# A change to a kernel

A Trainium2 kernel in raw Bass. Each change is traced through the code before it is run; then its result is given, and at the end why.

## The inputs

From the reference program:

~~~python
D_MODEL = 1024
BATCH = 1
SEQ = 256
DEPTH = 2
GRID_W = 64
HEAD_DIM = 128
ATTN_WIDTH = D_MODEL
N_HEADS = ATTN_WIDTH // HEAD_DIM
N_KV_HEADS = 2
GROUP = N_HEADS // N_KV_HEADS
KV_WIDTH = N_KV_HEADS * HEAD_DIM
Q_BLOCK = 128
ROPE_THETA = 10000.0
ROPE_HALF = HEAD_DIM // 2
POOL_WINDOWS = (2, 4, 8, 16)
N_POOL_GROUPS = 4
POOL_WIDTH = D_MODEL // 2
POOL_GROUP_DIM = POOL_WIDTH // N_POOL_GROUPS
IN_COLS = ATTN_WIDTH + 2 * KV_WIDTH + POOL_WIDTH + 2 * D_MODEL
N_PEER_HEADS = 8
PEER_QUERY_DIM = 512
SUBKEY_DIM = PEER_QUERY_DIM // 2
N_KEYS = 128
N_EXPERTS = N_KEYS * N_KEYS
PEER_TOPK = 16
TOKEN_BLOCK = 128
N_ADA = 6
EPS = 1e-6
CTX_LEN = 256
N_HEADS_2 = 16
HEAD_DIM_2 = D_MODEL // N_HEADS_2
D_FF = 2816
N_MIXERS = 2
NA_KH_MAX = 8
NA_KW = 16
NA_QC = 16
NA_KBW = 2 * NA_KW
CONV_W = 3
ROPE_BASE = 10000.0
N_MOD = 9
N_NA_LAYERS = (DEPTH + N_MIXERS - 1) // N_MIXERS
N_CONV_LAYERS = DEPTH // N_MIXERS
DN_ALPHA = (2.0 * DEPTH) ** 0.25
LN_EPS = 1e-6
def setup_inputs(seed=0):
    out = dict(first_inputs(seed))
    for name, value in second_inputs(seed + 1).items():
        if name != "x":
            out[name + "_2"] = value
    return out
def setup_inputs(seed=0):
    import zlib
    import numpy as np
    out = dict(_drawn_inputs(seed))
    spreads = {}
    factors = {'ada_b': 3.935,
     'norm_mix_w': 3.745,
     'q_norm_w': 8.0,
     'k_norm_w': 8.0,
     'pool_scale': 4.09,
     'norm_ffn_w': 2.795,
     'ctx_2': 200.0,
     'ada_b_2': 4.44,
     'na_rpb_2': 64.0,
     'c_ctx_2': 8.0}
    for name, (base, spread) in spreads.items():
        noise = np.random.default_rng([zlib.crc32(name.encode()), seed]).standard_normal(out[name].shape)
        drawn = base * np.exp(spread * noise) if base else spread * noise
        out[name] = jnp.asarray(drawn.astype(out[name].dtype))
    for name, factor in factors.items():
        out[name] = (out[name] * factor).astype(out[name].dtype)
    return out
~~~

## The kernel

This version passes the check below. Parts that the changes do not touch are left out, as marked.

~~~python
from collections import namedtuple
import numpy as np
import concourse.bass as bass
from concourse import mybir
from concourse.alu_op_type import AluOpType as ALU
F32 = mybir.dt.float32
F32R = mybir.dt.float32r
U32 = mybir.dt.uint32
ACT = mybir.ActivationFunctionType
AX = mybir.AxisListType
P = 128
D = 1024
KT = D // P
T = 256
TT = T // P
DEPTH = 2
GRID_W = 64
# ... lines 18 to 22 left out
PEER_HEADS, TOPK, KEYS = 8, 16, 128
LISTS = 2 * PEER_HEADS
QK_HEADS = HEADS + KV_HEADS
HEADS2, HEAD_DIM2 = 16, 64
FF_TILES = 22
ROWS = T // GRID_W
NA_KW = 16
RPB_H, RPB_W = 15, 31
ALPHA = (2.0 * DEPTH) ** 0.25
# ... lines 32 to 38 left out
UNIT = 1024
HALF = UNIT // 2
# ... lines 41 to 43 left out
    def put(stage, units, name, columns):
        assert len(units) == len(columns), (stage, len(units), len(columns))
        for k, column in zip(units, columns):
            out[stage, k] = (name, column)
# ... lines 48 to 72 left out
def plan():
# ... lines 74 to 76 left out
    def add(name, units, split, groups=0, source=None, skip=0):
# ... lines 78 to 87 left out
    for l in range(DEPTH):
# ... lines 89 to 96 left out
        add(f"expert_v.{l}", KEYS, True)
    add("ffn.0.0", 3 * FF_TILES, True, FF_TILES)
# ... lines 99 to 109 stand in the diff
    for name, units in (("fold1.0", 48), ("fold1.1", 48), ("fold2", 72 * DEPTH)):
        fold_at[name] = placed
# ... lines 112 to 127 left out
    place = {unit: q for q, unit in enumerate(order)}
# ... lines 129 to 144 left out
def operands_made():
# ... lines 146 to 151 left out
    out, n = {}, 0
    for name, tiles_ in order:
# ... lines 154 to 159 stand in the diff
        out[name] = (at, n)
        at += n
# ... lines 162 to 165 left out
    at, out = 0, {}
# ... lines 167 to 176 left out
class Seen:
    def __init__(self):
        self.at = {}
# ... lines 180 to 186 stand in the diff
    col_at, n_cols = column_places()
    tab_at, _ = table_places()
    def sb(name, shape, dt=F32):
        return ctx.enter_context(nc.sbuf_tensor(name, shape, dt))
    def sem(name):
        return ctx.enter_context(nc.semaphore(name))
    X = sb("X", [P, KT, T])
    XHL = sb("XHL", [P, KT, 2, T], F32R)
    XH, XL = XHL[:, :, 0, :], XHL[:, :, 1, :]
    raw = sb("raw", [P, 4, UNIT])
    wh = sb("wh", [P, 4, HALF], F32R)
    wl = sb("wl", [P, 4, HALF], F32R)
# ... lines 199 to 203 left out
    AH = nc.alloc_sbuf_tensor_at("AH", [P, 2, T], F32R, offset=side_at + 4 * 6 * T)
    AL = nc.alloc_sbuf_tensor_at("AL", [P, 2, T], F32R, offset=side_at + 4 * 8 * T)
# ... lines 206 to 214 left out
    arena = sb("arena", [P, T * KEYS])
# ... lines 216 to 218 left out
    ident = sb("ident", [P, P])
# ... lines 220 to 222 left out
    eps = sb("eps", [P, 1])
# ... lines 224 to 226 left out
        at = 72 * DEPTH if side else 72 * l
        return mod2[:, at + a:at + b]
    scale = sb("scale", [P, KT])
    coef = sb("coef", [P, 2, KT])
    view_coef = sb("view_coef", [P, 2, KT])
    routed = sb("routed", [P, 3, T])
# ... lines 233 to 238 stand in the diff
    def tiles(at, n, w=T):
        return arena[:, at:at + n * w].rearrange("p (n w) -> p n w", w=w)
    def spread(view, n):
        return view.unsqueeze(1).broadcast_to([P, n, view.shape[-1]])
    def column(name, k=0, n=1):
        at = col_at[name][0]
        return cols[:, at + k:at + k + n]
    gates = arena[:, :].rearrange("p (t j) -> p t j", j=KEYS)
    PROJ, SQ, QW, ROT, ROPED, RMS = 0, 8192, 10752, 13312, 15872, 18432
# ... lines 248 to 251 left out
    MODUL, ATTNO, MERGED = 12288, 8192, 14336
# ... lines 253 to 261 left out
    QT, KTL, KTC, TMP, VNAT = 16384, 18432, 22528, 26624, 28672
# ... lines 263 to 268 stand in the diff
    pool_pair = (in_arena("pool_h", [P, POOL_GROUPS, T], POOLX, F32R)[:, :, :],
# ... lines 270 to 281 left out
    c_experts = tiles(SUMS + D, 2, D // 2)
    unread_experts, unread_ffn = tiles(SUMS, 2, D // 2), tiles(QT, 2, D // 2)
# ... lines 284 to 289 stand in the diff
    halves_free = sem("halves_free")
    raw_used = sem("raw_used")
    group_free = sem("group_free")
# ... lines 293 to 296 left out
    stored = sem("stored")
# ... lines 298 to 309 left out
    stat_ready = sem("stat_ready")
    rms_ready = sem("rms_ready")
    m_ready = sem("m_ready")
    xh_ready = sem("xh_ready")
    xl_ready = sem("xl_ready")
    centred = sem("centred")
# ... lines 316 to 318 left out
    dve_step = sem("dve_step")
    act_step = sem("act_step")
    space_free = sem("space_free")
    x_done = sem("x_done")
# ... lines 323 to 360 left out
    evacuated = sem("evacuated")
# ... lines 362 to 365 left out
    view_ready = sem("view_ready")
    head_inverse = sem("head_inverse")
# ... lines 368 to 373 stand in the diff
    BATCHES = T // BATCH
    block = ctx.enter_context(nc.Block())
# ... lines 376 to 379 left out
    CTX_FROM = 103
    def ctx_tile_at(j, late):
        k, rest = divmod(j - late - CTX_FROM, 3)
# ... lines 383 to 385 left out
    def sum_closed(engine, st, half):
        engine.wait_ge(halves_free, SLOTS + 2 * (st.s + st.units - 1) + half + 1)
    @block.sync
    def _(sp):
        seen = Seen()
# ... lines 391 to 428 left out
        for st in stages.values():
# ... lines 430 to 444 left out
            if rounds > 0:
                per = 8 if st.split else 4
                with sp.Fori(0, rounds) as i:
                    for b in range(4):
                        q = st.q + 4 + b
                        s, v = released(q - 4)
                        sp.wait_ge(s, v + per * i)
# ... lines 452 to 454 left out
            for k in range(4 + 4 * max(rounds, 0), st.units):
# ... lines 456 to 465 stand in the diff
        pool.dma_start(cols[:, :], columns).then_inc(prepared, 16)
        pool.dma_start(ident[:, :], tables[:, tab_at["ident"][0]:tab_at["ident"][0] + P]).then_inc(prepared, 16)
        pool.dma_start(iota[:, :], tables[:, tab_at["iota"][0]:tab_at["iota"][0] + P]).then_inc(prepared, 16)
        pool.memset(mean_d[:, :], 1.0 / D).then_inc(constants_set, 1)
        pool.memset(eps[:, :], EPS).then_inc(constants_set, 1)
# ... lines 471 to 509 left out
        pool.dma_start(c_ffn, c_spill[0, :, :].rearrange("p (n w) -> p n w", w=D // 2)).then_inc(ffn_c_loaded, 16)
        pool.wait_ge(space_free, DEPTH)
        pool.dma_start(tiles(CTX, KT), ctx_in).then_inc(tables_loaded, 16)
        pool.dma_start(A(TAB2, 4 * T + P + GRID_W), tables[:, at2:at2 + 4 * T + P + GRID_W]).then_inc(tables_loaded, 16)
        for qb in range(TT):
            for r2 in range(2):
                row = 2 * qb + r2
                dst = arena[64 * r2:64 * r2 + 64, BIAS + qb * HEADS2 * T:BIAS + (qb + 1) * HEADS2 * T]
                pool.dma_start(dst.rearrange("p (h r) -> p h r", h=HEADS2),
# ... lines 519 to 531 stand in the diff
        steps = Steps()
        raws = {}
        def hi(st, k, i=0, per=0):
# ... lines 535 to 542 left out
        def group_done(st, k, i=0, per=0):
            act.wait_ge(halves_free, SLOTS + 2 * (st.s + k + 1) + 2 * per * i)
        def product(st, evacuate=None, a=0, b=None, then=None, opened=False, both=False):
# ... lines 546 to 551 left out
            def step(k, i, per):
                hi(st, k + 1, i, per)
                take(k, i, per)
# ... lines 555 to 578 left out
        def to_arena(at, func=ACT.Copy, scale=1.0):
            def evacuate(k, bank, released):
                act.activation(arena[:, bass.ds(at + k * T, T)], bank[:, 0:T], func, scale=scale)\
                   .then_inc(group_free, 1)
            return evacuate
        def pairs(st, nin, func, hooks=None, then=None, opened=False):
# ... lines 585 to 639 left out
        def operand(ks, source, shift=None, pair=first_pair):
            for k in ks:
                act.wait_ge(m_ready, seen("m_ready"))
                if shift is None:
                    act.activation(pair[0][:, k, :], source[:, k, :], ACT.Copy).then_inc(xh_ready, 1)
                else:
                    act.activation(pair[0][:, k, :], source[:, k, :], ACT.Identity, bias=shift(k)).then_inc(xh_ready, 1)
        def squares(view, sq, semaphore, name):
            for k in range(KT):
                if name is not None:
                    act.wait_ge(semaphore, seen(name))
                act.activation(A(sq + k * T, T), view[:, k, :], ACT.Square).then_inc(squares_ready, 1)
# ... lines 652 to 654 left out
        def take_table(func):
            act.activation(small[:, UNREAD:UNREAD + 1], eps[:, 0:1], func)
        def token_root(bank, func, dst, updates=0):
            if updates:
                act.wait_ge(view_ready, 1 + KT * updates)
            root(bank[:, 0:T], dst)
            take_table(func)
        def copy_sum(st):
            for half in range(2):
                sum_closed(act, st, half)
                act.activation(token_sums[:, 0, HALF * half:HALF * (half + 1)], banks[half][:, :],
                               ACT.Copy).then_inc(sum_copied[0], 1)
# ... lines 667 to 670 left out
        rms = A(RMS, T)
        modul = tiles(MODUL, KT)
# ... lines 673 to 805 left out
        ctx_tiles, modul, rms = tiles(CTX, KT), tiles(TMP, KT), A(RMS2, T)
        def shift_of(l, base, side):
            return lambda k: second_mod(l, base + k, base + k + 1, side)
        shift = lambda k: coef[:, 1, k:k + 1]
        def stream_root(bank, updates):
# ... lines 811 to 821 stand in the diff
            hooks[6 + n] = lambda n=n: operand((2 * n, 2 * n + 1), modul, shift_of(0, 0, 0), second_pair)
        pairs(stages["ffn.0.0"], 2, ACT.Silu, hooks, then=stages["ffn.0.0.x"], opened=True)
        def context_squares():
            seen("stat_ready")
            squares(ctx_tiles, ZSQ, centred, "centred")
        hooks = {-1: lambda: copy_sum(stages["ffn.0.0"]), 1: context_squares, 4: lambda: stream_root(banks[7][:, 0:T], 1)}
# ... lines 828 to 836 left out
        st = stages["kv_ctx"]
# ... lines 838 to 850 left out
        product(st, None, 15, 16, then=stages["qkv"])
        values(st, 2)
        st = stages["qkv"]
        product(st, to_arena(QT), 0, 16)
        product(st, None, 16, 24, then=stages["na_o"])
        values(st, 0)
        before = DEPTH * HEADS
# ... lines 858 to 871 left out
        for n in range(HEADS2):
            for i in range(2):
# ... lines 874 to 876 left out
                act.activation(A(PT2 + (n % 2) * 1024 + i * 512, 512), banks[2 + i][:, :],
                               ACT.Copy).then_inc(pt_copied, 1)
            if n + 2 < HEADS2:
                exps2(n + 2)
# ... lines 881 to 911 stand in the diff
        steps = Steps()
        tt_op = dve.tensor_tensor
        MUL, ADD, SUB = ALU.mult, ALU.add, ALU.subtract
        def step(ins):
            ins.then_inc(dve_step, steps.one())
        def settle():
            dve.wait_ge(dve_step, steps.n)
        def lo(st, k, i=0, per=0):
            s, q = st.s + k, place[st.name, k]
            for half in range(2):
                n = 2 * s + half
                dve.wait_ge(hi_ready, n + 1 + 2 * per * i)
                tt_op(wl[:, n % 4, :], raw[:, q % 4, HALF * half:HALF * (half + 1)], wh[:, n % 4, :].bitcast(F32),
                      SUB).then_inc(lo_ready, 1)
            if (st.name, k) in fold_after:
                fold(st.name, *fold_after[st.name, k])
# ... lines 928 to 946 left out
        def group_done(st, k, i=0, per=0):
            dve.wait_ge(halves_free, SLOTS + 2 * (st.s + k + 1) + 2 * per * i)
        def product(st, evacuate=None, a=0, b=None, then=None, opened=False):
# ... lines 950 to 981 left out
        def residual(factors):
            def evacuate(k, bank):
                dve.scalar_tensor_tensor(X[:, bass.ds(k, 1), :], bank[:, 0:T].unsqueeze(1), factors(k),
                                         X[:, bass.ds(k, 1), :], MUL, ADD).then_inc(group_free, 1)
            return evacuate
        def pairs(st, nin, combine, hooks=None, then=None, opened=False):
# ... lines 988 to 1054 left out
        def rest(ks, source, shift=None, pair=first_pair):
            for k in ks:
                dve.wait_ge(xh_ready, seen("xh_ready"))
                high = pair[0][:, k, :].bitcast(F32)
                if shift is None:
                    tt_op(pair[1][:, k, :], source[:, k, :], high, SUB).then_inc(xl_ready, 1)
                else:
                    dve.scalar_tensor_tensor(pair[1][:, k, :], source[:, k, :], shift(k), high, ADD,
                                             SUB).then_inc(xl_ready, 1)
        def scaled(ks, src, dst, factor, over=None):
# ... lines 1065 to 1070 left out
        def operand(src, dst, factor, shift, over=None, pair=first_pair):
            scaled((0, 1), src, dst, factor, over)
            for k in range(KT):
                rest((k,), dst, shift, pair)
                if k + 2 < KT:
                    scaled((k + 2,), src, dst, factor, over)
        def invert(rms):
            dve.wait_ge(rms_ready, seen("rms_ready"))
            step(dve.reciprocal(rms, rms))
            settle()
# ... lines 1081 to 1086 left out
        def add_bias(l, which, a, b, sides=1):
# ... lines 1088 to 1109 left out
        def modulation(l, base, n, side):
            return second_mod(l, base + 8 * n, base + 8 * (n + 1), side)
        def operand_coefficients(l, base, side, weight, bias=None):
# ... lines 1113 to 1125 left out
        X_ = X[:, :, :]
# ... lines 1127 to 1411 left out
            def gated(j, i=0, more=0):
                dve.wait_ge(h_loaded[j % 4], 16 * (KEYS // 4 * l + j // 4 + 1) + 16 * i)
                tt_op(AP_[:, j % 2, :].unsqueeze(2), HV[:, j % 4, :].unsqueeze(2),
                      gates[:, :, bass.ds(j + more, 1)], MUL).then_inc(gate_done, 1)
# ... lines 1416 to 1460 left out
        ctx_tiles, modul, rms = tiles(CTX, KT), tiles(TMP, KT), A(RMS2, T)
        factor, shift = (lambda k: coef[:, 0, k:k + 1]), (lambda k: coef[:, 1, k:k + 1])
        def stream_coefficients(weight, bias=None):
            step(dve.tensor_scalar(view_coef[:, 0, :], column(weight, 0, KT), ALPHA, None, MUL))
            if bias is None:
                dve.memset(view_coef[:, 1, :], 0.0).then_inc(view_coef_ready, 1)
            else:
                dve.tensor_scalar(view_coef[:, 1, :], column(bias, 0, KT), ALPHA, None, MUL)\
                    .then_inc(view_coef_ready, 1)
            settle()
# ... lines 1471 to 1476 stand in the diff
                tt_op(view[:, k, :], view[:, k, :], banks[6][:, 0:T], SUB).then_inc(centred, 1)
            seen("stat_ready")
        def update_view(ks):
            for k in ks:
                dve.scalar_tensor_tensor(X[:, k, :], X[:, k, :], view_coef[:, 0, k:k + 1], rms, MUL, MUL)\
                   .then_inc(view_step, 1)
        def ffn_combine(j, i, body, bank):
# ... lines 1484 to 1502 left out
        hooks = {-1: last_experts, 5: first_coefficients}
# ... lines 1504 to 1509 left out
        hooks[15] = context_gate
# ... lines 1511 to 1514 left out
        factor_of_sum = lambda k: scale[:, k:k + 1]
# ... lines 1516 to 1522 left out
        hooks = {-1: context_sum, 0: lambda: centre(ctx_tiles), 5: context_inverse, 6: context_normed}
# ... lines 1524 to 1533 left out
        st = stages["kv_ctx"]
        product(st, None, 0, 1)
        dve.wait_ge(view_ready, 1 + KT)
        stream_sum(stages["ffn.0.0.x"], factor_of_sum, X_, evacuated)
        product(st, None, 1, 3)
# ... lines 1539 to 1545 stand in the diff
            piece()
            product(st, None, n, n + 1, then=stages["qkv"])
        st = stages["qkv"]
# ... lines 1549 to 1567 left out
        before = DEPTH * HEADS
# ... lines 1569 to 1592 left out
        for n in range(HEADS2):
# ... lines 1594 to 1596 left out
                maxes2(n + 3)
# ... lines 1598 to 1645 stand in the diff
        def convolve(k):
            dve.wait_ge(group_free, 2 + st.g + 16 + k + 1)
# ... lines 1648 to 1655 left out
            tt_op(modul[:, k, :], conv[:, k, :], b_gate[:, k, :], MUL).then_inc(m_ready, 1)
# ... lines 1657 to 1676 stand in the diff
        acts = [0]
        pe.sem_inc(halves_free, SLOTS)
        pe.sem_inc(onehots_free, 2)
        pe.sem_inc(group_free, 2)
# ... lines 1681 to 1733 left out
        def product(st, a=0, b=None, pair=first_pair, opened=False, merged=False):
# ... lines 1735 to 1764 left out
        def outer(st, k, i, per, moving_h, moving_l, first, final):
            for half in range(2):
                n = 2 * (st.s + k) + half
                pe.wait_ge(lo_ready, n + 1 + 2 * per * i)
                for kk in range(4):
                    o = 4 * half + kk
# ... lines 1771 to 1777 stand in the diff
                for tt in range(TT):
                    out = banks[2 * tt + half][:, :]
                    high, low = AH[:, j, tt * P:(tt + 1) * P], AL[:, j, tt * P:(tt + 1) * P]
# ... lines 1781 to 1786 stand in the diff
                kt = k - (st.units - KT)
                for half in range(2):
                    n = 2 * (st.s + k) + half
                    pe.wait_ge(lo_ready, n + 1)
                    for tt in range(TT):
                        out, at = banks[2 * tt + half][:, :], slice(tt * P, (tt + 1) * P)
                        high, low = pair[0][:, kt, at], pair[1][:, kt, at]
# ... lines 1794 to 1797 left out
        def pairs(st, nin, hooks=None, pair=first_pair, before_acc=None, opened=False):
# ... lines 1799 to 1803 left out
            def first(j, i, body):
                g = st.g + j + 1
                pe.wait_ge(group_free, g + 1 + body * i)
                for c in range(nin):
# ... lines 1808 to 1810 left out
                    else:
# ... lines 1812 to 1818 stand in the diff
                    opening(st, [banks[4 + st.g % 2][:, c * T:(c + 1) * T] for c in range(2)], pair, True)
# ... lines 1820 to 1854 left out
        def column_mean(view, bank, semaphore, name):
            for k in range(KT):
                pe.wait_ge(semaphore, seen(name))
                last = pe.matmul(bank[:, 0:T], mean_d[:, :], view[:, k, :], start=k == 0, stop=k == KT - 1)
            last.then_inc(stat_ready, 1)
        def keep_busy(n, bank):
            for _ in range(n):
                pe.matmul(bank[:, 0:P], mean_d[:, :], mean_d[:, :], start=True, stop=True)
        def mean_square(sq, bank):
            column_mean(tiles(sq, KT), bank, squares_ready, "squares_ready")
# ... lines 1865 to 2028 left out
        ctx_tiles, X_ = tiles(CTX, KT), X[:, :, :]
# ... lines 2030 to 2035 left out
            column_mean(ctx_tiles, banks[6], evacuated, "evacuated")
# ... lines 2037 to 2039 left out
        st = stages["kv_ctx"]
# ... lines 2041 to 2051 left out
        st = stages["qkv"]
# ... lines 2053 to 2069 left out
        before = DEPTH * HEADS
# ... lines 2071 to 2113 left out
        for n in range(HEADS2):
            if n + 3 < HEADS2:
                scores2(n + 3)
# ... lines 2117 to 2143 stand in the diff
    def put(name, value):
        a, w = at[name]
        out[:, a:a + w] = value
# ... lines 2147 to 2153 left out
        half = d // (2 * quarter)
# ... lines 2155 to 2172 left out
    first = np.clip(qc - NA_KW // 2, 0, GRID_W - NA_KW)
# ... lines 2174 to 2176 left out
def tile_units(w):
    n = w.shape[1] // P
    return w.reshape(KT, P, n, P).transpose(2, 1, 0, 3).reshape(n, P, UNIT)
def column_units(w):
    return w.reshape(D, -1, P).transpose(1, 2, 0)
def fill_stream(i):
    stages, _, _, _, _, fold_at, placed = plan()
    stream = np.empty((placed, P, UNIT), np.float32)
    def put(name, units):
        at = stages[name].source
        stream[at:at + len(units)] = units
    for l in range(DEPTH):
# ... lines 2189 to 2199 left out
        for k in range(2):
# ... lines 2201 to 2203 left out
            first = np.where(f == 0, 0, 3 * f - 1)
# ... lines 2205 to 2208 left out
    for l in range(DEPTH):
        stream[fold_at[f"fold1.{l}"]:fold_at[f"fold1.{l}"] + 48] = column_units(i["ada_w"][l])
        stream[fold_at["fold2"] + 72 * l:fold_at["fold2"] + 72 * (l + 1)] = column_units(i["ada_w_2"][l])
# ... lines 2212 to 2220 stand in the diff
    out = np.empty((P, n), np.float32)
    def put(name, v):
        a, w = at[name]
        out[:, a:a + w] = np.asarray(v).reshape(w, P).T
# ... lines 2225 to 2247 left out
def kernel(**inputs):
# ... lines 2249 to 2252 left out
    arrays = {
# ... lines 2254 to 2267 stand in the diff
~~~

## The check

Each version is built for the chip and then run in the instruction-level simulator with its race detector on. The run must end, and the outputs must be finite and agree with the reference within bounds. A version can fail by a data race, a semaphore race, a deadlock, NaN or inf, wrong values, a read of memory that it has not written, or a refusal by the build. The simulator fills memory that was never written with NaN and refuses most reads of bytes that still belong to an earlier tile.

## Change 1, to the kernel above

~~~diff
--- before.py
+++ after.py
@@ -99,11 +99,11 @@
     add("ffn.0.0.x", 3 * FF_TILES, True, FF_TILES, source="ffn.0.0")
     add("kv_ctx", 16, True, 8, source="qkv_matrix", skip=8)
     add("qkv", 24, True, 16, source="qkv_matrix")
-    add("na_o", KT, True, KT)
+    add("na_o", KT, True)
     add("ffn.0.1", 3 * FF_TILES, True, FF_TILES)
     add("ffn.1.0", 3 * FF_TILES, True, FF_TILES)
     add("conv_in", 24, True, 24)
-    add("conv_o", KT, True, KT)
+    add("conv_o", KT, True)
     add("ffn.1.1", 3 * FF_TILES, True, FF_TILES)
     folds = folds_after()
     fold_at = {}
@@ -154,6 +154,8 @@
         n += tiles_
         out[name] = n
     return out
+BOUNDARIES = ("na_o", "ffn.0.1", "ffn.1.0", "conv_o", "ffn.1.1")
+NORM_OF = {"na_o": (0, 1), "ffn.0.1": (0, 2), "ffn.1.0": (1, 0), "conv_o": (1, 1), "ffn.1.1": (1, 2)}
 def column_places():
     at, out = 0, {}
     for name, n in COLUMNS:
@@ -180,7 +182,7 @@
     def __call__(self, name, k=1):
         self.at[name] = self.at.get(name, 0) + k
         return self.at[name]
-def build(nc, ctx, stream, columns, tables, x_in, ctx_in, rpb, c_rows, h_spill, c_spill, out):
+def build(nc, ctx, stream, columns, tables, x_in, ctx_in, rpb, c_rows, norm_rows, h_spill, c_spill, gate_spill, out):
     stages, order, place, spans, folded_units, fold_at, _ = plan()
     fold_after = folds_after()
     made = operands_made()
@@ -233,6 +235,14 @@
     c_kept = sb("c_kept", [P, 2, D // 2])
     small = sb("small", [P, 64])
     UNREAD = 62
+    XT = X[:, :, :].rearrange("p k t -> p (k t)").rearrange("p (n w) -> p n w", w=D)
+    CHUNKS = [(tt, half) for half in range(2) for tt in range(TT)]
+    def tokens_of(c):
+        tt, half = CHUNKS[c]
+        return XT[:, tt, HALF * half:HALF * (half + 1)]
+    def stat(at, n=1):
+        return small[:, at:at + n]
+    TOTAL, LOCAL, SPREAD, APART, BETWEEN, MEAN, VARIANCE, DEVIATION, INVERSE, OFFSET = (0, 4, 8, 12, 14, 16, 18, 20, 22, 24)
     banks = [ctx.enter_context(nc.psum_tensor(f"bank{i}", [P, 512], F32)) for i in range(8)]
     def A(at, n):
         return arena[:, at:at + n]
@@ -263,6 +273,9 @@
     ZSQ = VNAT
     PR2, PT2 = 10240, 12288
     CONV, CU, CT = 16384, 2048, 4352
+    GATE_ROW, GATE_SPREAD = 0, 1024
+    NORM_ROWS = (22528, 24576, 28672, 30720, 6400)
+    GATED, SQUARED = 12288, 14336
     X2HL = in_arena("X2HL", [P, KT, 2, T], X2, F32R)
     first_pair = (XH, XL, XHL[:, :, :, :].rearrange("p k two t -> p k (two t)"))
     second_pair = (X2HL[:, :, 0, :], X2HL[:, :, 1, :], X2HL[:, :, :, :].rearrange("p k two t -> p k (two t)"))
@@ -284,6 +297,13 @@
     token_sums = tiles(SUMS, TT, D)
     def turned_sum(o):
         return banks[(0, 2, 1, 3)[o // 2]][:, (o % 2) * T:(o % 2 + 1) * T]
+    def turned_tile(n, o):
+        return banks[((0, 2, 1, 3), (0, 2, 1, 3), (0, 1, 6, 7), (0, 2, 1, 3))[n][o // 2]][:, (o % 2) * T:(o % 2 + 1) * T]
+    def gate_row(half):
+        return arena[:, GATE_ROW + HALF * half:GATE_ROW + HALF * (half + 1)]
+    def norm_row(n, which, half):
+        at = NORM_ROWS[n] + D * which + HALF * half
+        return arena[:, at:at + HALF]
     raw_ready = [sem(f"raw_ready{i}") for i in range(4)]
     hi_ready = sem("hi_ready")
     lo_ready = sem("lo_ready")
@@ -368,6 +388,25 @@
     turned_used = sem("turned_used")
     inverse_spread = sem("inverse_spread")
     view_coef_ready = sem("view_coef_ready")
+    gate_column = sem("gate_column")
+    gate_spilled = sem("gate_spilled")
+    gate_loaded = sem("gate_loaded")
+    gate_ready = sem("gate_ready")
+    norms_loaded = sem("norms_loaded")
+    base_step = sem("base_step")
+    base_ready = sem("base_ready")
+    base_turned = sem("base_turned")
+    first_tokens = sem("first_tokens")
+    local_mean = sem("local_mean")
+    spread_ready = sem("spread_ready")
+    variance_ready = sem("variance_ready")
+    deviation_ready = sem("deviation_ready")
+    inverse_ready = sem("inverse_ready")
+    normed_first = sem("normed_first")
+    normed_second = sem("normed_second")
+    pair_turned = sem("pair_turned")
+    moved_ready = sem("moved_ready")
+    out_ready = sem("out_ready")
     OPENED = 2
     PAIR_BANKS, SWAP_BANKS = (4, 0), (0, 1, 2, 3, 6, 7, 6, 7)
     SLOTS = 4
@@ -456,10 +495,10 @@
                 q = st.q + k
                 sp.wait_ge(*released(q - 4))
                 sp.dma_start(raw[:, q % 4, :], stream[st.source + k, :, :]).then_inc(raw_ready[q % 4], 16)
-        for k in range(0, KT, 2):
-            sp.wait_ge(x_done, KT * DEPTH + k + 2)
-            sp.dma_start(out[:, k:k + 2, :], X[:, k:k + 2, :]).then_inc(stored, 16)
-        sp.wait_ge(stored, 16 * KT // 2)
+        for c, (tt, half) in enumerate(CHUNKS):
+            sp.wait_ge(out_ready, c + 1)
+            sp.dma_start(out[:, tt, HALF * half:HALF * (half + 1)], tokens_of(c)).then_inc(stored, 16)
+        sp.wait_ge(stored, 16 * len(CHUNKS))
     @block.gpsimd
     def _(pool):
         pool.dma_start(X[:, :, :], x_in).then_inc(x_loaded, 16)
@@ -519,13 +558,37 @@
                                rpb[:, :, (7 - row) * GRID_W:(7 - row + ROWS) * GRID_W]).then_inc(bias_loaded, 16)
         pool.wait_ge(tables_loaded, 64)
         pool.tensor_scalar(tiles(CTX, KT), tiles(CTX, KT), ALPHA, None, ALU.mult).then_inc(view_ready, 1)
-        for n, name in enumerate(("ffn.0.0.x", "qkv", "ffn.0.1", "ffn.1.0", "conv_in", "ffn.1.1")):
+        for n, name in enumerate(("ffn.0.0.x", "qkv")):
             pool.wait_ge(xl_ready, made[name])
             pool.wait_ge(view_coef_ready, n + 1)
             for k in range(KT):
                 pool.wait_ge(view_step, KT * n + k + 1)
                 pool.tensor_scalar(X[:, k, :], X[:, k, :], view_coef[:, 1, k:k + 1], None, ALU.add)\
                     .then_inc(view_ready, 1)
+        def load_gate(n):
+            pool.wait_ge(gate_column, n + 1)
+            pool.dma_start(gate_spill[n, :].rearrange("(p k) -> p k", k=KT), scale[:, :]).then_inc(gate_spilled, 16)
+            pool.wait_ge(gate_spilled, 16 * (n + 1))
+            pool.dma_start(A(GATE_SPREAD, D), gate_spill[n:n + 1, :].broadcast_to([P, D])).then_inc(gate_loaded, 16)
+            pool.wait_ge(gate_loaded, 16 * (n + 1))
+            pool.tensor_copy(A(GATE_ROW, D).rearrange("p (k w) -> p k w", w=P),
+                             A(GATE_SPREAD, D).rearrange("p (w k) -> p k w", k=KT)).then_inc(gate_ready, 1)
+        def load_norm(n):
+            for which in range(2):
+                pool.dma_start(A(NORM_ROWS[n] + D * which, D), norm_rows[2 * n + which:2 * n + which + 1, :]
+                               .broadcast_to([P, D])).then_inc(norms_loaded, 16)
+        load_gate(0)
+        for n, name in enumerate(("ffn.0.1", "ffn.1.0", "conv_in", "ffn.1.1")):
+            pool.wait_ge(xl_ready, made[name])
+            load_norm(n)
+            pool.wait_ge(norms_loaded, 32 * (n + 1))
+            for tt in range(TT):
+                pool.tensor_tensor(XT[:, tt, :], XT[:, tt, :], A(NORM_ROWS[n], D), ALU.mult).then_inc(base_step, 1)
+            for tt in range(TT):
+                pool.wait_ge(base_step, TT * n + tt + 1)
+                pool.tensor_tensor(XT[:, tt, :], XT[:, tt, :], A(NORM_ROWS[n] + D, D), ALU.add).then_inc(base_ready, 1)
+            load_gate(n + 1)
+        load_norm(4)
     @block.scalar
     def _(act):
         seen = Seen()
@@ -811,11 +874,26 @@
             if updates:
                 act.wait_ge(view_ready, 1 + KT * updates)
             root(bank, rms)
-        def layer_norm(updates, func=ACT.Silu):
-            seen("stat_ready")
-            take_table(ACT.Sqrt)
-            squares(X, ZSQ, centred, "centred")
-            token_root(banks[7], func, rms, updates)
+        def token_statistics(n):
+            for c in range(len(CHUNKS)):
+                act.wait_ge(local_mean, len(CHUNKS) * n + c + 1)
+                act.activation(A(SQUARED + HALF * c, HALF), tokens_of(c), ACT.Square, bias=stat(LOCAL + c),
+                               accum_out=stat(SPREAD + c)).then_inc(spread_ready, 1)
+            act.wait_ge(variance_ready, n + 1)
+            act.activation(stat(DEVIATION, TT), stat(VARIANCE, TT), ACT.Sqrt, bias=eps[:, 0:1],
+                           scale=1.0 / D).then_inc(deviation_ready, 1)
+        def boundary(n, func=ACT.Silu):
+            token_statistics(n)
+            act.wait_ge(inverse_ready, n + 1)
+            for half in range(2):
+                part = XT[:, 0, HALF * half:HALF * (half + 1)]
+                act.activation(part, part, ACT.Identity, bias=stat(OFFSET), scale=stat(INVERSE)).then_inc(normed_first, 1)
+            for k in range(KT):
+                act.wait_ge(pair_turned, KT // 2 * n + k // 2 + 1)
+                act.activation(XH[:, k, :], turned_tile(n, k), ACT.Identity, bias=coef[:, 1, k:k + 1],
+                               scale=coef[:, 0, k:k + 1]).then_inc(xh_ready, 1)
+            if func is not None:
+                take_table(func)
         hooks = {-1: lambda: copy_sum(stages[f"expert_v.{DEPTH - 1}"]), 0: lambda: squares(X, ZSQ, x_done, "x_done"),
                  4: lambda: stream_root(banks[6][:, 0:T], 0)}
         for n in range(4):
@@ -881,31 +959,28 @@
             if n % 2 == 0 and n:
                 head_pair_out(n // 2 - 1)
         head_pair_out(KT - 1)
+        take_table(ACT.Sqrt)
         product(stages["na_o"], then=stages["ffn.0.1"], both=True)
-        layer_norm(2)
-        operand(range(KT), modul, shift)
+        boundary(0)
         pairs(stages["ffn.0.1"], 2, ACT.Silu, then=stages["ffn.1.0"], opened=True)
-        copy_sum(stages["ffn.0.1"])
+        take_table(ACT.Sqrt)
         hi(stages["ffn.1.0"], 1)
-        layer_norm(3)
-        operand(range(KT), modul, shift)
+        boundary(1)
         pairs(stages["ffn.1.0"], 2, ACT.Silu, then=stages["conv_in"], opened=True)
-        copy_sum(stages["ffn.1.0"])
+        take_table(ACT.Sqrt)
         hi(stages["conv_in"], 1)
-        layer_norm(4)
-        operand(range(KT), modul, shift)
-        product(stages["conv_in"], to_arena(CONV), then=stages["conv_o"], opened=True)
-        operand(range(KT), modul)
-        product(stages["conv_o"], then=stages["ffn.1.1"], both=True)
-        layer_norm(5)
-        operand(range(KT), modul, shift)
+        boundary(2, None)
+        st = stages["conv_o"]
+        product(stages["conv_in"], to_arena(CONV), then=st, opened=True)
+        operand((0, 1), modul)
+        for k in range(2, KT):
+            product(st, None, k - 2, k - 1)
+            operand((k,), modul)
+        product(st, None, KT - 2, KT, then=stages["ffn.1.1"], both=True)
+        boundary(3)
         pairs(stages["ffn.1.1"], 2, ACT.Silu, opened=True)
-        copy_sum(stages["ffn.1.1"])
-        layer_norm(6)
-        for k in range(KT):
-            act.wait_ge(centred, seen("centred"))
-            act.activation(X[:, k, :], X[:, k, :], ACT.Identity, bias=column("ln_b.1.2", k),
-                           scale=column("ln_g.1.2", k)).then_inc(x_done, 1)
+        take_table(ACT.Sqrt)
+        token_statistics(4)
     @block.vector
     def _(dve):
         seen = Seen()
@@ -1471,6 +1546,10 @@
         def residual_factor(l, base, side, res):
             step(dve.tensor_scalar(scale[:, :], modulation(l, base, 2, side), res, None, MUL))
             settle()
+        def gate_factor(l, base, res, n):
+            if n:
+                dve.wait_ge(gate_ready, n)
+            dve.tensor_scalar(scale[:, :], modulation(l, base, 2, 0), res, None, MUL).then_inc(gate_column, 1)
         def centre(view, tile_wise=True):
             dve.wait_ge(stat_ready, seen("stat_ready"))
             for k in range(KT):
@@ -1539,7 +1618,10 @@
         operand_coefficients(0, 24, 0, "ln_g.0.0", "ln_b.0.0")
         stream_coefficients("ln_g.0.0", "ln_b.0.0")
         centre(X_)
-        product(st, None, 3, 9)
+        product(st, None, 3, 8)
+        add_bias(0, 2, 40, 48)
+        gate_factor(0, 24, 1.0, 0)
+        product(st, None, 8, 9)
         invert(rms)
         product(st, None, 9, 11)
         for n, piece in pieces(11, X_, rms, shift, second_pair).items():
@@ -1598,48 +1680,111 @@
             if n % 2 == 0 and n:
                 rest_of_head(n // 2 - 1)
         rest_of_head(KT - 1)
-        dve.wait_ge(view_ready, 1 + 2 * KT)
-        add_bias(0, 2, 40, 48)
         add_bias(0, 2, 48, 72)
-        residual_factor(0, 24, 0, 1.0)
         def coefficients(l, which, next_l, next_base):
-            name = (f"ln_g.{l}.{which}", f"ln_b.{l}.{which}")
-            operand_coefficients(next_l, next_base, 0, *name)
-            stream_coefficients(*name)
-        def layer_norm(then):
-            centre(X_)
-            lo(then, 1)
-            invert(rms)
-            operand(X_, modul, factor, shift, rms)
-        def ffn(name, l, which, updates, then, after=None):
+            operand_coefficients(next_l, next_base, 0, f"ln_g.{l}.{which}", f"ln_b.{l}.{which}")
+        def lo_half(st, k, half):
+            n, q = 2 * (st.s + k) + half, place[st.name, k]
+            dve.wait_ge(hi_ready, n + 1)
+            tt_op(wl[:, n % 4, :], raw[:, q % 4, HALF * half:HALF * (half + 1)], wh[:, n % 4, :].bitcast(F32),
+                  SUB).then_inc(lo_ready, 1)
+        def token_sums_closed(st, n):
+            base_scale = ALPHA if n else 1.0
+            at = {}
+            def gated(c):
+                tt, half = CHUNKS[c]
+                if tt == 0:
+                    dve.wait_ge(first_tokens, 2 * n + half + 1)
+                else:
+                    sum_closed(dve, st, half)
+                step(tt_op(A(GATED + HALF * c, HALF), banks[2 * tt + half][:, :], gate_row(half), MUL))
+                at["gated", c] = steps.n
+            def added(c):
+                tt, half = CHUNKS[c]
+                base = tokens_of(c) if n else banks[4 + 2 * tt + half][:, :]
+                dve.wait_ge(dve_step, at["gated", c])
+                step(dve.scalar_tensor_tensor(tokens_of(c), base, base_scale, A(GATED + HALF * c, HALF), MUL, ADD,
+                                              accum_out=stat(TOTAL + c)))
+                at["added", c] = steps.n
+            def mean(c):
+                dve.wait_ge(dve_step, at["added", c])
+                dve.tensor_scalar(stat(LOCAL + c), stat(TOTAL + c), -1.0 / HALF, None, MUL).then_inc(local_mean, 1)
+            dve.wait_ge(gate_ready, n + 1)
+            if n:
+                dve.wait_ge(base_ready, TT * n)
+            gated(0)
+            gated(1)
+            if n == 0:
+                dve.wait_ge(base_turned, 1)
+            added(0)
+            gated(2)
+            added(1)
+            mean(0)
+            gated(3)
+            added(2)
+            mean(1)
+            added(3)
+            mean(2)
+            mean(3)
+            dve.wait_ge(local_mean, len(CHUNKS) * (n + 1))
+            step(tt_op(stat(APART, TT), stat(LOCAL, TT), stat(LOCAL + TT, TT), SUB))
+            step(tt_op(stat(MEAN, TT), stat(LOCAL, TT), stat(LOCAL + TT, TT), ADD))
+            settle()
+            step(dve.scalar_tensor_tensor(stat(BETWEEN, TT), stat(APART, TT), HALF / 2.0, stat(APART, TT), MUL, MUL))
+            step(dve.tensor_scalar(stat(MEAN, TT), stat(MEAN, TT), 0.5, None, MUL))
+            settle()
+            dve.wait_ge(spread_ready, len(CHUNKS) * n + 2)
+            step(tt_op(stat(BETWEEN, TT), stat(BETWEEN, TT), stat(SPREAD, TT), ADD))
+        def variance(n):
+            dve.wait_ge(spread_ready, len(CHUNKS) * (n + 1))
+            settle()
+            tt_op(stat(VARIANCE, TT), stat(BETWEEN, TT), stat(SPREAD + TT, TT), ADD).then_inc(variance_ready, 1)
+        def inverse(n):
+            dve.wait_ge(deviation_ready, n + 1)
+            step(dve.reciprocal(stat(INVERSE, TT), stat(DEVIATION, TT)))
+            settle()
+        def boundary(st, n, then):
+            token_sums_closed(st, n)
+            lo_half(then, 1, 0)
+            variance(n)
+            lo_half(then, 1, 1)
+            inverse(n)
+            tt_op(stat(OFFSET, 1), stat(MEAN, 1), stat(INVERSE, 1), MUL).then_inc(inverse_ready, 1)
+            for half in range(2):
+                part = XT[:, 1, HALF * half:HALF * (half + 1)]
+                dve.tensor_scalar(part, part, stat(MEAN + 1), stat(INVERSE + 1), ADD, MUL).then_inc(normed_second, 1)
+            if (then.name, 1) in fold_after:
+                fold(then.name, *fold_after[then.name, 1])
+            def moved(k):
+                dve.wait_ge(pair_turned, KT // 2 * n + k // 2 + 1)
+                dve.tensor_scalar(modul[:, k, :], turned_tile(n, k), coef[:, 0, k:k + 1], coef[:, 1, k:k + 1], MUL,
+                                  ADD).then_inc(moved_ready, 1)
+            moved(0)
+            for k in range(KT):
+                if k + 1 < KT:
+                    moved(k + 1)
+                dve.wait_ge(moved_ready, KT * n + k + 1)
+                rest((k,), modul)
+        def ffn(name, l, which, n, then, after=None):
             def coefficients_after():
                 if name == "ffn.1.1":
                     add_bias(1, 2, 64, 72)
-                residual_factor(l, 0 if which == 0 else 48, 0, 0.5)
+                gate_factor(l, 0 if which == 0 else 48, 0.5, n)
                 if after is not None:
-                    dve.wait_ge(view_ready, 1 + KT * updates)
                     add_bias(1, 2, *((0, 24) if after == (1, 0) else (24, 40)))
                     coefficients(l, which, *after)
-            hooks = {n + 1: lambda n=n: update_view((2 * n, 2 * n + 1)) for n in range(4)}
-            hooks[8] = coefficients_after
-            pairs(stages[name], 2, ffn_combine, hooks, then=then, opened=True)
-            dve.wait_ge(view_ready, 1 + KT * updates)
-            stream_sum(stages[name], factor_of_sum, X_, evacuated)
+            pairs(stages[name], 2, ffn_combine, {8: coefficients_after}, then=then, opened=True)
         coefficients(0, 1, 0, 48)
-        product(stages["na_o"], residual(lambda k: scale[:, bass.ds(k, 1)]), then=stages["ffn.0.1"])
-        layer_norm(stages["ffn.0.1"])
-        ffn("ffn.0.1", 0, 2, 3, stages["ffn.1.0"], (1, 0))
-        layer_norm(stages["ffn.1.0"])
-        ffn("ffn.1.0", 1, 0, 4, stages["conv_in"], (1, 24))
-        layer_norm(stages["conv_in"])
+        product(stages["na_o"], None, then=stages["ffn.0.1"])
+        boundary(stages["na_o"], 0, stages["ffn.0.1"])
+        ffn("ffn.0.1", 0, 2, 1, stages["ffn.1.0"], (1, 0))
+        boundary(stages["ffn.0.1"], 1, stages["ffn.1.0"])
+        ffn("ffn.1.0", 1, 0, 2, stages["conv_in"], (1, 24))
+        boundary(stages["ffn.1.0"], 2, stages["conv_in"])
         st = stages["conv_in"]
         cu, conv = tiles(CU, KT, T + 2), tiles(CT, KT)
         b_gate, c_gate, hv = tiles(CONV, KT), tiles(CONV + 8 * T, KT), tiles(CONV + 16 * T, KT)
-        product(st, None, 0, 3, opened=True)
-        for k in range(KT):
-            update_view((k,))
-            product(st, None, 3 + k, 4 + k)
-        product(st, None, 11, 12)
+        product(st, None, 0, 12, opened=True)
         step(dve.memset(A(CU, KT * (T + 2)), 0.0))
         settle()
         product(st, None, 12, 17)
@@ -1657,20 +1802,43 @@
         for k in range(KT - 1):
             product(st, None, 17 + k, 18 + k, then=stages["conv_o"])
             convolve(k)
-        rest((0, 1, 2, 3, 4, 5), modul)
+        co = stages["conv_o"]
+        rest((0, 1), modul)
+        product(co, None, 0, 1)
         convolve(KT - 1)
-        rest((6, 7), modul)
-        dve.wait_ge(view_ready, 1 + 5 * KT)
+        rest((2,), modul)
+        for k in range(3, KT):
+            product(co, None, k - 2, k - 1)
+            rest((k,), modul)
         add_bias(1, 2, 40, 64)
-        residual_factor(1, 24, 0, 1.0)
+        gate_factor(1, 24, 1.0, 3)
         coefficients(1, 1, 1, 48)
-        product(stages["conv_o"], residual(lambda k: scale[:, bass.ds(k, 1)]), then=stages["ffn.1.1"])
-        layer_norm(stages["ffn.1.1"])
-        ffn("ffn.1.1", 1, 2, 6, None)
-        centre(X_)
-        invert(rms)
-        for k in range(KT):
-            tt_op(X[:, k, :], X[:, k, :], rms, MUL).then_inc(centred, 1)
+        product(co, None, KT - 2, KT, then=stages["ffn.1.1"])
+        boundary(co, 3, stages["ffn.1.1"])
+        ffn("ffn.1.1", 1, 2, 4, None)
+        token_sums_closed(stages["ffn.1.1"], 4)
+        def weighted_out(c):
+            dve.wait_ge(dve_step, centre_known)
+            tt, half = CHUNKS[c]
+            step(dve.scalar_tensor_tensor(A(GATED + HALF * c, HALF), tokens_of(c), stat(MEAN + tt), norm_row(4, 0, half),
+                                          ADD, MUL))
+            return steps.n
+        def finished(c, weighted_at):
+            dve.wait_ge(dve_step, weighted_at)
+            tt, half = CHUNKS[c]
+            dve.scalar_tensor_tensor(tokens_of(c), A(GATED + HALF * c, HALF), stat(INVERSE + tt), norm_row(4, 1, half), MUL,
+                                     ADD).then_inc(out_ready, 1)
+        dve.wait_ge(norms_loaded, 32 * 5)
+        centre_known = steps.n
+        begun = [weighted_out(0)]
+        variance(4)
+        begun += [weighted_out(1), weighted_out(2)]
+        inverse(4)
+        finished(0, begun[0])
+        finished(1, begun[1])
+        begun.append(weighted_out(3))
+        finished(2, begun[2])
+        finished(3, begun[3])
     @block.tensor
     def _(pe):
         seen = Seen()
@@ -1771,7 +1939,7 @@
                     last = three(banks[o // 2][:, (o % 2) * T:(o % 2 + 1) * T], n, P * kk, P * (kk + 1), moving_h,
                                  moving_l, first and o % 2 == 0, final and o % 2 == 1, True)
                 last.then_inc(halves_free, 1)
-        def token_rows(st, k, i, per, j, first, final):
+        def token_rows(st, k, i, per, j, first, final, by_tokens=False):
             for half in range(2):
                 n = 2 * (st.s + k) + half
                 pe.wait_ge(lo_ready, n + 1 + 2 * per * i)
@@ -1781,6 +1949,8 @@
                     pe.matmul(out, high, wh[:, n % 4, :], start=first, stop=False)
                     pe.matmul(out, high, wl[:, n % 4, :], start=False, stop=False)
                     last = pe.matmul(out, low, wh[:, n % 4, :], start=False, stop=final)
+                    if final and by_tokens and tt == 0:
+                        last.then_inc(first_tokens, 1)
                 last.then_inc(halves_free, 1)
         def value_rows(st, a, b, pair):
             for k in range(a, b):
@@ -1812,7 +1982,8 @@
                         tile(st, k, i, body * per, banks[4 + g % 2][:, c * T:(c + 1) * T], pair)
             def last(j, i, body, start=False, final=False):
                 pe.wait_ge(act_ready, acts[0] + j + 1 + body * i)
-                token_rows(st, min(nin + j * per + nin, count * per - 1), i, body * per, j % 2, start, final)
+                token_rows(st, min(nin + j * per + nin, count * per - 1), i, body * per, j % 2, start, final,
+                           st.name in BOUNDARIES)
             if opened:
                 pe.wait_ge(group_free, st.g + 1)
                 if summed_from:
@@ -2117,27 +2288,56 @@
             if n + 1 < HEADS2:
                 turn_probs2(n + 1)
             values2(n)
-        product(stages["na_o"])
-        def stream_norm(semaphore, name):
-            column_mean(X_, banks[6], semaphore, name)
-            mean_square(ZSQ, banks[7])
-            keep_busy(14, banks[0])
-        seen.at["group_free"] = 2 + stages["na_o"].g
-        stream_norm(group_free, "group_free")
+        def projection_rows(st, a, b):
+            for k in range(a, b):
+                pe.wait_ge(xl_ready, made[st.name] - KT + k + 1)
+                for half in range(2):
+                    n = 2 * (st.s + k) + half
+                    pe.wait_ge(lo_ready, n + 1)
+                    for tt in range(TT):
+                        out, at = banks[2 * tt + half][:, :], slice(tt * P, (tt + 1) * P)
+                        high, low = XH[:, k, at], XL[:, k, at]
+                        pe.matmul(out, high, wh[:, n % 4, :], start=k == 0, stop=False)
+                        pe.matmul(out, high, wl[:, n % 4, :], start=False, stop=False)
+                        last = pe.matmul(out, low, wh[:, n % 4, :], start=False, stop=k == KT - 1)
+                        if k == KT - 1 and tt == 0:
+                            last.then_inc(first_tokens, 1)
+                    last.then_inc(halves_free, 1)
+        def boundary(n):
+            pe.wait_ge(local_mean, len(CHUNKS) * n + 1)
+            keep_busy(18, banks[4])
+            for half in range(2):
+                pe.wait_ge(normed_first, 2 * n + half + 1)
+                pe.wait_ge(normed_second, 2 * n + half + 1)
+                for o in range(4 * half, 4 * half + 4):
+                    for tt in range(TT):
+                        last = pe.transpose(turned_tile(n, o)[:, tt * P:(tt + 1) * P], XT[:, tt, o * P:(o + 1) * P],
+                                            ident[:, :])
+                    if o % 2:
+                        last.then_inc(pair_turned, 1)
+        projection_rows(stages["na_o"], 0, KT - 1)
+        pe.wait_ge(view_ready, 1 + 2 * KT)
+        pe.wait_ge(xl_ready, made["na_o"])
+        for tt in range(TT):
+            for o in range(KT):
+                last = pe.transpose(banks[4 + 2 * tt + o // 4][:, (o % 4) * P:(o % 4 + 1) * P],
+                                    X[:, o, tt * P:(tt + 1) * P], ident[:, :])
+        last.then_inc(base_turned, 1)
+        projection_rows(stages["na_o"], KT - 1, KT)
+        boundary(0)
         pairs(stages["ffn.0.1"], 2, opened=True)
-        turn_sum()
-        stream_norm(evacuated, "evacuated")
+        keep_busy(8, banks[4])
+        boundary(1)
         pairs(stages["ffn.1.0"], 2, opened=True)
-        turn_sum()
-        stream_norm(evacuated, "evacuated")
+        keep_busy(8, banks[4])
+        boundary(2)
         product(stages["conv_in"], opened=True)
-        keep_busy(10, banks[0])
-        product(stages["conv_o"])
-        seen.at["group_free"] = 2 + stages["conv_o"].g
-        stream_norm(group_free, "group_free")
+        pe.wait_ge(group_free, 2 + stages["conv_in"].g + 2)
+        keep_busy(4, banks[0])
+        projection_rows(stages["conv_o"], 0, KT)
+        keep_busy(8, banks[4])
+        boundary(3)
         pairs(stages["ffn.1.1"], 2, opened=True)
-        turn_sum()
-        stream_norm(evacuated, "evacuated")
 def shape_tables():
     at, n = table_places()
     out = np.zeros((P, n), np.float32)
@@ -2212,9 +2412,9 @@
     put("qkv", tile_units(i["na_w_qkv_2"][0]))
     at = stages["qkv"].source + 2 * KT
     stream[at:at + KT] = i["na_w_qkv_2"][0][:, 2 * D:].reshape(KT, P, UNIT)
-    put("na_o", tile_units(i["na_w_out_2"][0]))
+    put("na_o", i["na_w_out_2"][0].reshape(KT, P, UNIT))
     put("conv_in", tile_units(i["sc_w_in_2"][0]))
-    put("conv_o", tile_units(i["sc_w_out_2"][0]))
+    put("conv_o", i["sc_w_out_2"][0].reshape(KT, P, UNIT))
     return stream
 def fill_columns(i):
     at, n = column_places()
@@ -2254,14 +2454,16 @@
         "stream": fill_stream(i), "columns": fill_columns(i), "tables": shape_tables(),
         "x_t": transposed_tokens(i["x"]), "ctx_t": transposed_tokens(i["ctx_2"]), "rpb": skewed_bias(i["na_rpb_2"][0]),
         "c_rows": np.stack([np.tile(i[name].reshape(1, D), (P, 1)) for name in ("c", "c_2", "c_ctx_2")]),
+        "norm_rows": np.stack([i[name][NORM_OF[at]] for at in BOUNDARIES for name in ("ln_g_2", "ln_b_2")]),
     }
     nc = bacc.Bacc("TRN2", target_bir_lowering=False, num_devices=1)
     args = [nc.dram_tensor(name, a.shape, F32, kind="ExternalInput").ap() for name, a in arrays.items()]
-    out = nc.dram_tensor("out_t", (P, KT, T), F32, kind="ExternalOutput").ap()
+    out = nc.dram_tensor("out_t", (P, TT, D), F32, kind="ExternalOutput").ap()
     h_spill = nc.dram_tensor("h_spill", (KEYS, P, T), F32, kind="Internal").ap()
     c_spill = nc.dram_tensor("c_spill", (2, P, D), F32, kind="Internal").ap()
+    gate_spill = nc.dram_tensor("gate_spill", (len(BOUNDARIES), D), F32, kind="Internal").ap()
     with ExitStack() as ctx:
-        build(nc, ctx, *args, h_spill, c_spill, out)
+        build(nc, ctx, *args, h_spill, c_spill, gate_spill, out)
     r = run_bass_kernel_spmd(nc, [arrays], core_ids=[0])
     y = r.results[0]["out_t"]
-    return np.ascontiguousarray(y.transpose(1, 0, 2).reshape(D, T).T)[None]
+    return np.ascontiguousarray(y.transpose(1, 0, 2).reshape(T, D))[None]
~~~

### Trace

1. Hunks in order.
- Stages: `na_o` and `conv_o` lose their 8 output groups each, so later `st.g` values fall by 8 or 16.
- `build` gains `norm_rows` and `gate_spill`. X gets a token view `XT` of [P,2,1024], `small` columns 0 to 25 hold statistics, and the arena gets new offsets.
- `turned_tile`, 19 new semaphores, and an output stored in token form.
- Pool: two view updates stay; `load_gate`, `load_norm` and in-place `XT` updates are added.
- ACT, DVE and PE: each boundary becomes token-wise, with sums in banks 0 to 3 and 16 transposes back. Host packing and output shape follow.

2. Arena offsets. `GATE_ROW` is 0..1024 and `GATE_SPREAD` 1024..2048. CU is 2048..4112, CT 4352..6400, and norm row 4 is 6400..8448. GATED is 12288..14336, SQUARED 14336..16384, CONV 16384..22528. Norm rows 0 to 3 are 22528..24576, 24576..26624, 28672..30720 and 30720..32768. `modul` at TMP is 26624..28672. Nothing printed overlaps while live. GATED shares PT2 at boundary 0, but `first_tokens` comes from PE after `values2(15)`. What CTX, BIAS, TAB2 and X2 occupy in 0..2048 during attention is left out, so that point rests on no printed line.

3. Gate transport. `scale[p,k]` lands at DRAM index 8p+k. The Pool copy "p (w k) -> p k w" puts index 8w+k at 128k+w, the true channel. Can `scale` be rewritten before its DMA reads it? `gate_factor` for n waits `gate_ready, n`, which follows both DMAs of gate n-1. Can `GATE_ROW` be overwritten under boundary n-1? `gate_column` reaches n+1 only after that boundary's settled DVE work. Counts are 1,2,3,4,5 at n=0,1,2,3,4. The early `add_bias(0,2,40,48)` needs the folded columns by then; the fold placement is left out.

4. Sums closing. For c=0..3 the chunks are (0,0),(1,0),(0,1),(1,1), in banks 0,2,1,3. tt=0 waits `first_tokens >= 2n+half+1`; tt=1 waits `sum_closed`. Each boundary's final unit increments `first_tokens` twice, in `projection_rows` or in `token_rows` with `st.name in BOUNDARIES`. `ffn.0.0.x` is not a member, so it adds nothing. Values 2,4,6,8,10 agree. PE leaves bank 0 for bank 2 before DVE reads bank 0, so no collision arises there.

5. Base at n=0. PE transposes X into banks 4+2tt+o//4 after `view_ready` 17 and `xl_ready` at `made["na_o"]`. `added` reads bank 4+2tt+half and then writes X after `base_turned`; all of X has been read by then. Only one input is in PSUM. The view already carries ALPHA, so `base_scale` 1.0 is right; later bases are g·x+b times ALPHA. `keep_busy(18, banks[4])` waits `local_mean >= 1`, which follows `added(0)`, the sole bank 4 reader at n=0. The other adds use 6, 5 and 7.

6. Statistics. LOCAL is minus the mean of 512; Square with that bias sums squared deviations. The between term is 256·d², equal to 2·512·(d/2)². MEAN is negated, so ADD then MUL normalises tt=1 and OFFSET = MEAN·INVERSE serves ACT for tt=0. The Trainium skill on VectorE says a same-engine read-after-write is not protected by the drain. Every dependent read here has a `dve_step` wait, `settle`, or a wait on `local_mean` or `moved_ready`. In the last block `weighted_out` waits `centre_known` and `finished` waits its own product's step, including c=3.

7. In-place normalisation. Does DVE overwrite `XT[:,1]` while ACT squares it? `inverse` waits `deviation_ready`, issued behind all four Squares on ACT's FIFO. ACT writes `XT[:,0]` after `inverse_ready`. PE waits both `normed_*` at 2n+1 and 2n+2. Pool then waits `xl_ready` of the next stage, which requires `pair_turned`, hence completed transposes. `base_step` orders multiply and add; DVE waits `base_ready` 2n.

8. Turned banks. PE fills one bank with o=2m and 2m+1, then increments `pair_turned`; values per boundary are 4n+1..4n+4. Readers of bank 0 therefore never meet PE writing it. ACT and DVE both read the same turned tile after the same wait. The Trainium skill on PSUM says two engines reading one bank and quadrant can collide on silicon. Whether the simulator's race check counts read against read is not stated; as a data race two reads are no conflict. This stays the largest doubt. The next stage's accumulation into these banks needs `act_ready`, behind every `xl_ready`, so both readers are finished.

9. Weight slots. `lo_half(then,1,half)` reuses the slot of unit s-1 of the closing stage; chunks 1 and 3 waited both halves closed. The folded unit is handled after it. For `conv_o`, ACT runs operand 0,1, product 0..1, operand 2, product 1..2 and so on to 6..8; DVE has rest 0,1, product 0..1, convolve 7, rest 2, product 1..2, ending 6..8. Every hi precedes its lo, and m_ready 7 precedes operand 7: no cycle. Could `projection_rows(conv_o)` write banks 2 or 3 before `conv_in` is evacuated? Its `xl_ready` for k=0 follows ACT's operand, issued after all of ACT's evacuations in FIFO order. That closes it.

10. Pool progress. Load order is gate 0, base 0, gate 1, through base 3, gate 4, norm 4. DVE issues `gate_column` n+1 before boundary n, and boundary n needs base n-1, already passed. No cycle. `norms_loaded` reaches 160, matching `32 * 5`.

11. Removed waits. `sum_copied`, `evacuated` and `centred` users vanish on both sides together. `view_ready` now ends at 17, and no printed wait asks more after `stream_root(…, 1)` (9) and the PE wait of 17. DRAM output [P,2,1024] transposed (1,0,2) gives token tt·128+p. Row packing `reshape(KT,P,UNIT)` gives input tile k as rows, as `projection_rows` uses it. Argument order matches `arrays`.

12. Weighing. No certain fault appears. The riskiest new access is the DVE write of token sums over X at boundary 0, closed by `dve.wait_ge(base_turned, 1)`. Remaining doubts are the shared reads of turned banks, the unseen occupant of arena 0..2048, and the unseen fold timing. The forecast is a pass.

Verdict before the run: it passes the check (chance of passing: 70 in 100).

### Result

The version failed with a data race.

~~~text
PsumBankConflict: PSUM bank conflict (core 0): Activation READ(bank0) and the earlier DVE READ(bank0) both use PSUM bank 0, partitions 0-31, and nothing orders them: the earlier instruction is DVE instruction #4298 and engine Activation is only synchronized with DVE instructions through #4295.
Prior Instruction I-17926 : DVE TensorScalarPtr wait:S[pair_turned]>=1 out=[dt.float32@arena_set+26880:[[32768, 128], [1, 256]]] in=[dt.float32@bank0_set+256:[[512, 128], [1, 256]], dt.float32@coef_set+1:[[16, 128], [1, 1]], dt.float32@coef_set+9:[[16, 128], [1, 1]]] op0=AluOpType.mult reverse0=False op1=AluOpType.add reverse1=False apply_transpose=False is_tensor_scalar_addr=False is_scalar_tensor_tensor=False is_tensor_tensor_scan=False negate_second_output=False  update:S[moved_ready]++1
Current Instruction I-9539 : ACT Activation wait:S[pair_turned]>=1 out=[dt.float32r@XHL_set:[[4096, 128], [1, 256]]] in=[dt.float32@bank0_set:[[512, 128], [1, 256]], dt.float32@coef_set+8:[[16, 128], [1, 1]], dt.float32@coef_set:[[16, 128], [1, 1]], 0] func=ActivationFunctionType.Identity  update:S[xh_ready]++1
~~~

## Trying a fix

Step 8 found this doubt: I-17926, the DVE `moved(1)`, and I-9539, the ACT read of tile 0, both read bank 0 after `pair_turned` 1, unordered (#4298 against #4295). ACT can take the finished `modul` tile from SBUF behind `moved_ready`, leaving one PSUM reader at every boundary.

~~~diff
--- before.py
+++ after.py
@@ -890,7 +890,6 @@
                 act.activation(part, part, ACT.Identity, bias=stat(OFFSET), scale=stat(INVERSE)).then_inc(normed_first, 1)
             for k in range(KT):
-                act.wait_ge(pair_turned, KT // 2 * n + k // 2 + 1)
-                act.activation(XH[:, k, :], turned_tile(n, k), ACT.Identity, bias=coef[:, 1, k:k + 1],
-                               scale=coef[:, 0, k:k + 1]).then_inc(xh_ready, 1)
+                act.wait_ge(moved_ready, KT * n + k + 1)
+                act.activation(XH[:, k, :], modul[:, k, :], ACT.Copy).then_inc(xh_ready, 1)
             if func is not None:
                 take_table(func)
~~~

Only DVE now reads the turned banks, at all four boundaries. `moved(k)` never waits for the ACT copy of the same tile, so no cycle forms, and the `moved_ready` counts run from 8n+1 to 8n+8. `rest` still waits `xh_ready` before it reads both parts. `modul` already holds scale and shift, so the split keeps its values. What remains is a second fault behind the first, most likely in left-out bank choices of `conv_in` or in arena overlaps. Chance of passing: 72 in 100.

The patched version passed the check.

The pass confirms that the two readers of the turned banks were the only fault the check found; the patched version was not run on a chip. The patch cures it. It gives up the overlap in which ACT scaled tile `k` beside DVE. Another place is DVE's `moved(k)`: it could wait until `xh_ready` covers both tiles of its bank; no run tested that.

## Why change 1 failed

The deciding rule is the check's own, that both uses of a bank need an order, and it is also in the Trainium skill on PSUM: two engines on one bank and quadrant collide, reads against reads included. A shared wait on PE's increment gives no such order.

Before the change, `operand(range(KT), modul, shift)` on ACT waited `m_ready` and read `modul` from SBUF, which DVE had scaled from X. The PSUM results were apart: DVE's `centre` read `banks[6]` and ACT's `token_root` read `banks[7]`.

On a chip, overlapping reads raise `PSUM_COLLISION`, and the PSUM page measured mostly wrong data for ScalarE and VectorE reads. This kernel's overlap on a chip is not run.

The trace in hindsight. Step 8 reached the place and left it as a doubt: "as a data race two reads are no conflict". It cited the PSUM page's collision rule, yet assumed that the check might exempt reads. That page names "ScalarE-read with VectorE-read included", and the result shows that the check counts such a pair as a data race. Step 8's own bank argument covered only PE against the readers, never ACT against DVE. Its last sentence, on `act_ready`, is also too wide: the printed wait on `act_ready` stands in `pairs`, while boundary 2 is followed by `product(stages["conv_in"], opened=True)`, whose waits are left out.

Step 12 then ranked the base overwrite of X as the riskiest access and listed the shared reads as a leftover doubt.

A smaller slip is in step 1: the new boundary statistics use `small` in columns 0 to 24, since `OFFSET` is 24 and one column wide. The doubts on arena 0..2048 and on fold timing rest on left-out lines; the patched version leaves both places unchanged and passed in the simulator.

To carry over. When a change lets ScalarE and VectorE both take data from PSUM, check every pair of their accesses by bank and quadrant, reads against reads too. A shared wait on the producer orders neither reader against the other.
